# Moving the SSM output matmuls one half-segment later and interleaving them with the projection strips, with the evacuation and semaphore counts shifted to match

A Trainium2 kernel in raw Bass, reviewed for correctness before it was run.

## The reference

~~~python
import math
import jax, jax.numpy as jnp
from jax import lax
import numpy as np
D_MODEL = 1024
BATCH = 1
SEQ = 256
DEPTH = 1
DEC_BATCH = 8
DEC_SEQ = 1
PAST_LEN = 2048
PAGE_SIZE = 128
D_CONV = D_MODEL
CONV_W = 3
D_SSM = D_MODEL
SSM_H = 16
SSM_GROUPS = D_SSM // SSM_H
STATE_N = 64
DT_MIN = 0.001
DT_MAX = 0.1
N_EXPERTS = 64
TOP_K = 8
N_ROUTE_GROUPS = 8
TOPK_GROUPS = 4
D_EXPERT = 256
D_SHARED = 256
ROUTED_SCALE = 2.5
LN_EPS = 1e-5
ALPHA = (2.0 * DEPTH) ** 0.25
BETA = (8.0 * DEPTH) ** -0.25
D_IN = 3 * D_CONV + D_SSM + 2 * D_MODEL
kernel_name = "hybrid_shortconv_s5_moe_decode_step"
F32 = jnp.float32
def layer_norm(x, g, b):
    xf = x.astype(F32)
    mu = jnp.mean(xf, axis=-1, keepdims=True)
    var = jnp.mean(jnp.square(xf - mu), axis=-1, keepdims=True)
    y = (xf - mu) * lax.rsqrt(var + LN_EPS) * g.astype(F32) + b.astype(F32)
    return y.astype(x.dtype)
def short_conv(u, prev, w):
    L = u.shape[1]
    full = jnp.concatenate([prev.astype(u.dtype), u], axis=1)
    y = full[:, 0:L] * w[0]
    for k in range(1, CONV_W):
        y = y + full[:, k:k + L] * w[k]
    return y, full[:, L:]
def ssm_discretize(a_re, a_im, log_dt):
    dt = jnp.exp(log_dt.astype(F32))[:, None]
    ar = a_re.astype(F32)
    ai = a_im.astype(F32)
    mag = jnp.exp(ar * dt)
    lr = mag * jnp.cos(ai * dt)
    li = mag * jnp.sin(ai * dt)
    den = ar * ar + ai * ai
    fr = ((lr - 1.0) * ar + li * ai) / den
    fi = (li * ar - (lr - 1.0) * ai) / den
    return lr, li, fr, fi
def ssm_combine(e1, e2):
    a1r, a1i, b1r, b1i = e1
    a2r, a2i, b2r, b2i = e2
    return (a2r * a1r - a2i * a1i,
            a2r * a1i + a2i * a1r,
            a2r * b1r - a2i * b1i + b2r,
            a2r * b1i + a2i * b1r + b2i)
def ssm_branch(u, h0r, h0i, a_re, a_im, log_dt, b_re, b_im, c_re, c_im, d_skip):
    bsz, L, _ = u.shape
    uf = u.astype(F32)
    ug = uf.reshape(bsz, L, SSM_GROUPS, SSM_H)
    lr, li, fr, fi = ssm_discretize(a_re, a_im, log_dt)
    br = b_re.astype(F32)
    bi = b_im.astype(F32)
    bbr = fr[..., None] * br - fi[..., None] * bi
    bbi = fr[..., None] * bi + fi[..., None] * br
    xr = jnp.einsum('blgh,gnh->blgn', ug, bbr)
    xi = jnp.einsum('blgh,gnh->blgn', ug, bbi)
    h0r = h0r.astype(F32)
    h0i = h0i.astype(F32)
    xr = xr.at[:, 0].add(lr * h0r - li * h0i)
    xi = xi.at[:, 0].add(lr * h0i + li * h0r)
    ar = jnp.broadcast_to(lr, (1, L) + lr.shape)
    ai = jnp.broadcast_to(li, (1, L) + li.shape)
    _, _, hr, hi = lax.associative_scan(ssm_combine, (ar, ai, xr, xi), axis=1)
    y = (jnp.einsum('blgn,ghn->blgh', hr, c_re.astype(F32))
         - jnp.einsum('blgn,ghn->blgh', hi, c_im.astype(F32)))
    y = y.reshape(bsz, L, D_SSM) + d_skip.astype(F32) * uf
    return y, hr[:, -1], hi[:, -1]
def moe_ffn(x, w_router, router_bias, w_gate, w_up, w_down, ws_gate, ws_up, ws_down):
    bsz, L, D = x.shape
    t = x.reshape(-1, D)
    scores = jax.nn.sigmoid(t.astype(F32) @ w_router.astype(F32))
    biased = scores + router_bias.astype(F32)
    grp = biased.reshape(-1, N_ROUTE_GROUPS, N_EXPERTS // N_ROUTE_GROUPS)
    grp_score = jnp.sum(lax.top_k(grp, 2)[0], axis=-1)
    _, gidx = lax.top_k(grp_score, TOPK_GROUPS)
    gmask = jnp.sum(jax.nn.one_hot(gidx, N_ROUTE_GROUPS, dtype=F32), axis=-2)
    emask = jnp.repeat(gmask, N_EXPERTS // N_ROUTE_GROUPS, axis=-1)
    _, eidx = lax.top_k(jnp.where(emask > 0, biased, -jnp.inf), TOP_K)
    w = jnp.take_along_axis(scores, eidx, axis=-1)
    w = w / jnp.sum(w, axis=-1, keepdims=True) * ROUTED_SCALE
    comb = jnp.sum(jax.nn.one_hot(eidx, N_EXPERTS, dtype=F32) * w[..., None], axis=-2)
    h = jax.nn.silu(jnp.einsum('td,edf->tef', t, w_gate)) * jnp.einsum('td,edf->tef', t, w_up)
    routed = jnp.einsum('tef,efd->td', h * comb[..., None].astype(h.dtype), w_down)
    shared = (jax.nn.silu(t @ ws_gate) * (t @ ws_up)) @ ws_down
    return (routed + shared).reshape(bsz, L, D)
def hybrid_layer(x, conv_prev, h0r, h0i, p):
    split_at = [D_CONV, 2 * D_CONV, 3 * D_CONV, 3 * D_CONV + D_SSM, 3 * D_CONV + D_SSM + D_MODEL]
    proj = x @ p['w_in'] + p['b_in']
    bg, cg, xc, us, ga, gb = jnp.split(proj, split_at, axis=-1)
    conv_out, conv_new = short_conv(cg * xc, conv_prev, p['conv_w'])
    ya = (bg * conv_out) @ p['w_conv_out']
    ys, hr, hi = ssm_branch(us, h0r, h0i, p['a_re'], p['a_im'], p['log_dt'],
                            p['ssm_b_re'], p['ssm_b_im'], p['ssm_c_re'], p['ssm_c_im'], p['ssm_d'])
    z = jax.nn.gelu(ys).astype(x.dtype)
    glu = z * jax.nn.sigmoid(z @ p['w_glu'] + p['b_glu'])
    yb = glu @ p['w_ssm_out']
    m = jax.nn.sigmoid(ga) * ya + jax.nn.sigmoid(gb) * yb
    x = layer_norm(ALPHA * x + m @ p['w_o'], p['ln1_g'], p['ln1_b'])
    f = moe_ffn(x, p['w_router'], p['router_bias'], p['w_gate'], p['w_up'], p['w_down'],
                p['ws_gate'], p['ws_up'], p['ws_down'])
    x = layer_norm(ALPHA * x + f, p['ln2_g'], p['ln2_b'])
    return x, conv_new, hr, hi
def run_trunk(x, conv_st, re_st, im_st, params):
    convs, res, ims = [], [], []
    for l in range(DEPTH):
        p = {k: v[l] for k, v in params.items()}
        x, c, r, i = hybrid_layer(x, conv_st[l], re_st[l], im_st[l], p)
        convs.append(c)
        res.append(r)
        ims.append(i)
    return x, jnp.stack(convs), jnp.stack(res), jnp.stack(ims)
def setup_inputs(seed: int = 0) -> dict:
    key = jax.random.key(seed)
    ks = jax.random.split(key, 33)
    nrm = lambda k, s, sc: jax.random.normal(k, s, F32) * sc
    L_ = DEPTH
    n_idx = jnp.arange(STATE_N, dtype=F32)
    return {
        'x_prompt': nrm(ks[0], (BATCH, SEQ, D_MODEL), 1.0),
        'x_sample': nrm(ks[1], (DEC_BATCH, DEC_SEQ, D_MODEL), 1.0),
        'state_conv': nrm(ks[2], (L_, DEC_BATCH, CONV_W - 1, D_CONV), 0.5),
        'state_ssm_re': nrm(ks[3], (L_, DEC_BATCH, SSM_GROUPS, STATE_N), 0.5),
        'state_ssm_im': nrm(ks[4], (L_, DEC_BATCH, SSM_GROUPS, STATE_N), 0.5),
        'w_in': nrm(ks[5], (L_, D_MODEL, D_IN), D_MODEL ** -0.5),
        'b_in': nrm(ks[6], (L_, D_IN), 0.02),
        'conv_w': nrm(ks[7], (L_, CONV_W, D_CONV), CONV_W ** -0.5),
        'w_conv_out': nrm(ks[8], (L_, D_CONV, D_MODEL), D_CONV ** -0.5),
        'a_re': -0.5 * jnp.exp(nrm(ks[9], (L_, SSM_GROUPS, STATE_N), 0.01)),
        'a_im': math.pi * n_idx + nrm(ks[10], (L_, SSM_GROUPS, STATE_N), 0.01),
        'log_dt': jax.random.uniform(ks[11], (L_, SSM_GROUPS), F32, math.log(DT_MIN), math.log(DT_MAX)),
        'ssm_b_re': nrm(ks[12], (L_, SSM_GROUPS, STATE_N, SSM_H), (2.0 * SSM_H) ** -0.5),
        'ssm_b_im': nrm(ks[13], (L_, SSM_GROUPS, STATE_N, SSM_H), (2.0 * SSM_H) ** -0.5),
        'ssm_c_re': nrm(ks[14], (L_, SSM_GROUPS, SSM_H, STATE_N), STATE_N ** -0.5),
        'ssm_c_im': nrm(ks[15], (L_, SSM_GROUPS, SSM_H, STATE_N), STATE_N ** -0.5),
        'ssm_d': nrm(ks[16], (L_, D_SSM), 1.0),
        'w_glu': nrm(ks[17], (L_, D_SSM, D_SSM), D_SSM ** -0.5),
        'b_glu': nrm(ks[18], (L_, D_SSM), 0.02),
        'w_ssm_out': nrm(ks[19], (L_, D_SSM, D_MODEL), D_SSM ** -0.5),
        'w_o': nrm(ks[20], (L_, D_MODEL, D_MODEL), BETA * D_MODEL ** -0.5),
        'ln1_g': 1.0 + nrm(ks[21], (L_, D_MODEL), 0.02),
        'ln1_b': nrm(ks[22], (L_, D_MODEL), 0.02),
        'w_router': nrm(ks[23], (L_, D_MODEL, N_EXPERTS), D_MODEL ** -0.5),
        'router_bias': nrm(ks[24], (L_, N_EXPERTS), 0.01),
        'w_gate': nrm(ks[25], (L_, N_EXPERTS, D_MODEL, D_EXPERT), D_MODEL ** -0.5),
        'w_up': nrm(ks[26], (L_, N_EXPERTS, D_MODEL, D_EXPERT), D_MODEL ** -0.5),
        'w_down': nrm(ks[27], (L_, N_EXPERTS, D_EXPERT, D_MODEL), BETA * D_EXPERT ** -0.5),
        'ws_gate': nrm(ks[28], (L_, D_MODEL, D_SHARED), D_MODEL ** -0.5),
        'ws_up': nrm(ks[29], (L_, D_MODEL, D_SHARED), D_MODEL ** -0.5),
        'ws_down': nrm(ks[30], (L_, D_SHARED, D_MODEL), BETA * D_SHARED ** -0.5),
        'ln2_g': 1.0 + nrm(ks[31], (L_, D_MODEL), 0.02),
        'ln2_b': nrm(ks[32], (L_, D_MODEL), 0.02),
    }
def reference(x_prompt, x_sample, state_conv, state_ssm_re, state_ssm_im,
              w_in, b_in, conv_w, w_conv_out, a_re, a_im, log_dt,
              ssm_b_re, ssm_b_im, ssm_c_re, ssm_c_im, ssm_d, w_glu, b_glu, w_ssm_out, w_o,
              ln1_g, ln1_b, w_router, router_bias, w_gate, w_up, w_down,
              ws_gate, ws_up, ws_down, ln2_g, ln2_b):
    params = {
        'w_in': w_in, 'b_in': b_in, 'conv_w': conv_w, 'w_conv_out': w_conv_out,
        'a_re': a_re, 'a_im': a_im, 'log_dt': log_dt,
        'ssm_b_re': ssm_b_re, 'ssm_b_im': ssm_b_im, 'ssm_c_re': ssm_c_re, 'ssm_c_im': ssm_c_im,
        'ssm_d': ssm_d, 'w_glu': w_glu, 'b_glu': b_glu, 'w_ssm_out': w_ssm_out, 'w_o': w_o,
        'ln1_g': ln1_g, 'ln1_b': ln1_b, 'w_router': w_router, 'router_bias': router_bias,
        'w_gate': w_gate, 'w_up': w_up, 'w_down': w_down,
        'ws_gate': ws_gate, 'ws_up': ws_up, 'ws_down': ws_down,
        'ln2_g': ln2_g, 'ln2_b': ln2_b,
    }
    bsz = x_prompt.shape[0]
    zero_conv = jnp.zeros((DEPTH, bsz, CONV_W - 1, D_CONV), x_prompt.dtype)
    zero_ssm = jnp.zeros((DEPTH, bsz, SSM_GROUPS, STATE_N), F32)
    y_prompt, conv_p, re_p, im_p = run_trunk(x_prompt, zero_conv, zero_ssm, zero_ssm, params)
    y_sample, conv_s, re_s, im_s = run_trunk(x_sample, state_conv, state_ssm_re, state_ssm_im, params)
    return (y_prompt, y_sample, conv_p, re_p, im_p, conv_s, re_s, im_s)
_drawn_inputs = setup_inputs
def setup_inputs(seed=0):
    import zlib
    import numpy as np
    out = dict(_drawn_inputs(seed))
    spreads = {}
    factors = {'a_re': 8.0, 'b_glu': 7.341, 'ln2_g': 2.892, 'ln2_b': 2.741}
    for name, (base, spread) in spreads.items():
        noise = np.random.default_rng([zlib.crc32(name.encode()), seed]).standard_normal(out[name].shape)
        drawn = base * np.exp(spread * noise) if base else spread * noise
        out[name] = __import__('jax').numpy.asarray(drawn.astype(out[name].dtype))
    for name, factor in factors.items():
        out[name] = (out[name] * factor).astype(out[name].dtype)
    return out
~~~

## The kernel before

This version passed the check below.

Parts that the change does not touch are left out, as marked.

~~~python
from contextlib import ExitStack
import numpy as np
import concourse.bass as bass
from concourse import mybir
ALU = mybir.AluOpType
ACT = mybir.ActivationFunctionType
AX = mybir.AxisListType
F32 = mybir.dt.float32
I32 = mybir.dt.int32
P = 128
D = 1024
KC = D // P
LP = 256
NS = 8
T = LP + NS
G, H, N = 64, 16, 64
NT = G * N // P
PB = P // 32
SEG = 64
NSEG = LP // SEG
HT = NT // 2
HC = KC // 2
E = 64
F = 256
FC = F // P
TOPK, RG, TOPG = 8, 8, 4
EG = E // RG
ROUTED_SCALE = 2.5
EPS = 1e-5
ALPHA = 2.0 ** 0.25
TC = 3
US, CG, XC, BG, GA, GB = range(6)
LOOP_STRIPS = 5 * KC
PER_SEG = LOOP_STRIPS // NSEG
RING = 8
V_BIN = 0
V_BGLU = V_BIN + 6 * KC
V_CW = V_BGLU + KC
V_D = V_CW + 3 * KC
V_LN = V_D + KC
V_ARE = V_LN + 4 * KC
V_AIM = V_ARE + NT
V_LDT = V_AIM + NT
V_RB = V_LDT + NT
NV = V_RB + E
EXP_C = [1.0 / 5040, 1.0 / 720, 1.0 / 120, 1.0 / 24, 1.0 / 6, 0.5, 1.0, 1.0]
LN2_HI, LN2_LO = 0.693359375, -2.12194440e-4
PI2_A, PI2_B, PI2_C = 6.28125, 1.9350051879882812e-03, 3.0199159819567e-07
MAGIC = 12582912.0
GONE = -1e30
# ... lines 51 to 59 left out
def build(nc, x_t, w_front, vecs, b_sm, c_sm, h0, conv_state, w_router, w_gu, ln2_rows, w_dn,
          o_y, o_conv_p, o_conv_s, o_ssm_p, o_ssm_s):
    with ExitStack() as ctx:
        def sb(name, shape, dt=F32):
            return ctx.enter_context(nc.sbuf_tensor(name, shape, dt))
        def sem(name):
            return ctx.enter_context(nc.semaphore(name))
# ... lines 67 to 77 left out
        psum = ctx.enter_context(nc.psum_tensor("banks", [P, 8, 512], F32))
# ... lines 79 to 168 left out
        with ExitStack() as fctx:
            def fsb(name, shape, dt=F32):
                return fctx.enter_context(nc.sbuf_tensor(name, shape, dt))
# ... lines 172 to 190 left out
            with nc.Block() as block:
                @block.sync
                def _(sp):
                    sp.dma_start(vec[:], vecs).then_inc(s_vec, 16)
                    sp.dma_start(xT[:], x_t).then_inc(s_x, 16)
                    sp.dma_start(ring[:, 0], w_front[0]).then_inc(slot_loaded[0], 16)
                    sp.dma_start(b_in_sm, b_sm).then_inc(s_bc, 16)
                    sp.dma_start(cS[:], c_sm).then_inc(s_bc, 16)
                    for n in range(1, KC):
                        sp.dma_start(ring[:, n], w_front[n]).then_inc(slot_loaded[n], 16)
                    sp.dma_start(h0s[:], h0).then_inc(s_h0, 16)
                    sp.dma_start(cst[:], conv_state).then_inc(s_cst, 16)
                    with sp.Fori(0, NSEG) as g:
                        for j in range(PER_SEG):
                            n = g * PER_SEG + (KC + j)
                            sp.wait_ge(strips_done, n - 4)
                            sp.dma_start(ring[:, j % 5], w_front[bass.ds(n, 1)].rearrange("o p f -> (o p) f")).then_inc(slot_loaded[j % 5], 16)
                    for j in range(4):
                        sp.wait_ge(strips_done, 6 * KC + j - 3)
                        sp.dma_start(ring[:, j], w_front[6 * KC + j]).then_inc(slot_loaded[j], 16)
                    sp.wait_ge(s_fin_ready, 1)
# ... lines 212 to 216 left out
                def _(pool):
                    pool.sem_inc(h_ready, 1)
                    st = Steps(pool, pool_own)
                    st.did(pool.memset(ones[:], 1.0))
# ... lines 221 to 223 left out
                    pool.wait_ge(s_bc, 32)
                    pool.tensor_scalar(cS[:, 1], cS[:, 1], -1.0, None, ALU.mult).then_inc(negc_ready, 1)
                    with pool.Fori(0, NSEG) as g:
                        for half in range(2):
                            k = g * 2 + half
                            pool.wait_ge(demod_done, k + 2)
                            pool.wait_ge(scan_done, k + 1)
                            pool.tensor_tensor(xt[:, 0], prod[:, 0], prod[:, 1], ALU.add).then_inc(xt_ready, 1)
                            pool.tensor_tensor(xt[:, 1], prod[:, 2], prod[:, 3], ALU.subtract).then_inc(xt_ready, 1)
                            pool.wait_ge(rot_done, k + 1)
                            pool.wait_ge(cy_ready, k + 1)
                            pool.tensor_tensor(hh[:, half, 0], prod[:, 0], prod[:, 1], ALU.subtract).then_inc(h_ready, 1)
                            pool.tensor_tensor(hh[:, half, 1], prod[:, 2], prod[:, 3], ALU.add).then_inc(h_ready, 1)
                @block.scalar
                def _(act):
                    act.sem_inc(y_evac, 1)
                    act.wait_ge(s_vec, 16)
                    for n in range(KC):
                        act.wait_ge(strips_done, n + 1)
                        act.activation(us[:, n], psum[:, 5 + n % 2, 0:T], ACT.Identity,
                                       bias=vec[:, V_BIN + n:V_BIN + n + 1]).then_inc(bank_free[n % 2], 1)
                        if n == 0:
                            act.wait_ge(angles_ready, 1)
                            act.activation(sml[:, 8:10], sml[:, 8:10], ACT.Sin).then_inc(sines_ready, 1)
                    act.wait_ge(bank_free[0], KC // 2)
                    act.wait_ge(bank_free[1], KC // 2)
                    act.wait_ge(bt_turned, 1)
                    for r in range(2):
                        act.activation(bT[:, r].rearrange("p (a c) s -> p a (c s)", a=2), psum[:, 2 * r:2 * r + 2, :], ACT.Copy).then_inc(bt_ready, 1)
                    with act.Fori(0, NSEG) as g:
                        act.wait_ge(bx_ready, g * 2 + 1)
                        act.activation(seg_u[:], us[:, :, bass.ds(g * SEG, SEG)], ACT.Copy).then_inc(seg_copied, 1)
                        for half in range(2):
                            for j in range(5 * half, 5 * half + 5):
                                s = g * PER_SEG + j
                                act.wait_ge(strips_done, s + (KC + 1))
                                act.activation(proj[:, bass.ds(s, 1), :].rearrange("p o t -> p (o t)"), psum[:, 5 + j % 2, 0:T], ACT.Identity,
                                               bias=vec[:, bass.ds(s + (V_BIN + KC), 1)]).then_inc(bank_free[j % 2], 1)
                            act.wait_ge(cy_ready, g * 2 + (half + 2))
                            act.activation(ys[:, HC * half:HC * half + HC, bass.ds(g * SEG, SEG)],
                                           psum[:, 4, 0:HC * SEG].rearrange("p (c t) -> p c t", c=HC), ACT.Copy).then_inc(y_evac, 1)
                    act.wait_ge(sy_ready, 1)
                    act.activation(ys[:, :, LP:T], psum[:, 4, 0:KC * NS].rearrange("p (c t) -> p c t", c=KC), ACT.Copy).then_inc(y_evac, 1)
                @block.vector
                def _(dve):
                    dve.sem_inc(demod_done, 1)
                    dve.sem_inc(scan_done, 1)
                    st = Steps(dve, dve_own)
                    def do(ins):
                        st.did(ins)
                        st.settle()
                    V = vec
                    a_re, a_im, ldt = (V[:, c:c + NT] for c in (V_ARE, V_AIM, V_LDT))
                    S = [sml[:, i] for i in range(24)]
                    dt_, ard, aid, mag, lr, li, fr, fi = S[0:8]
                    sin_, cos_, t0, t1, t2, t3 = S[8:14]
                    def exp(out, x):
                        do(dve.tensor_scalar(t0, x, 1.4426950408889634, MAGIC, ALU.mult, ALU.add))
                        do(dve.tensor_scalar(t0, t0, -MAGIC, None, ALU.add))
                        do(dve.tensor_scalar(t0, t0, -126.0, 127.0, ALU.max, ALU.min))
                        do(dve.scalar_tensor_tensor(t1, t0, -LN2_HI, x, ALU.mult, ALU.add))
                        do(dve.scalar_tensor_tensor(t1, t0, -LN2_LO, t1, ALU.mult, ALU.add))
                        do(dve.tensor_scalar(t2, t1, EXP_C[0], None, ALU.mult))
                        for c in EXP_C[1:-1]:
                            do(dve.scalar_tensor_tensor(t2, t2, c, t1, ALU.add, ALU.mult))
                        do(dve.tensor_scalar(t3.bitcast(I32), t0, 127.0, 8388608.0, ALU.add, ALU.mult))
# ... lines 290 to 294 left out
                    do(dve.tensor_scalar(t0, aid, 0.15915494309189535, MAGIC, ALU.mult, ALU.add))
                    do(dve.tensor_scalar(t0, t0, -MAGIC, None, ALU.add))
                    do(dve.scalar_tensor_tensor(t1, t0, -PI2_A, aid, ALU.mult, ALU.add))
                    do(dve.scalar_tensor_tensor(t1, t0, -PI2_B, t1, ALU.mult, ALU.add))
# ... lines 299 to 311 left out
                    do(dve.reciprocal(t0, t0))
                    do(dve.tensor_scalar(t1, lr, -1.0, None, ALU.add))
                    do(dve.tensor_tensor(t2, t1, a_re, ALU.mult))
                    do(dve.tensor_tensor(t3, li, a_im, ALU.mult))
# ... lines 316 to 335 left out
                    m = 1
                    while m < SEG:
                        c0, s0 = cosT[:, :, 0:m], sinT[:, :, 0:m]
                        c1, s1 = cosT[:, :, m:2 * m], sinT[:, :, m:2 * m]
# ... lines 340 to 350 left out
                        st.did(dve.tensor_tensor(wc, t0, t1, ALU.subtract))
                        do(dve.tensor_scalar(ws, t2, 2.0, None, ALU.mult))
                        vc, vs, wc, ws = wc, ws, (S[16] if wc is S[14] else S[14]), (S[17] if ws is S[15] else S[15])
                        m *= 2
                    do(dve.tensor_copy(decay[:], wide(mag, SEG)))
                    dve.memset(decay[:, :, 0:1], 0.0).then_inc(tables_ready, 1)
                    dve.wait_ge(tables_ready, 1)
                    dve.wait_ge(bt_turned, 1)
                    for half in range(2):
                        do(dve.memset(hh[:, half, :, :, SEG - 1:SEG], 0.0))
                    with dve.Fori(0, NSEG) as g:
                        for half in range(2):
                            k = g * 2 + half
                            tiles = slice(HT * half, HT * half + HT)
                            ct, sn = by_ci(cosT[:, tiles]), by_ci(sinT[:, tiles])
                            dve.wait_ge(bx_ready, k + 2)
                            dve.wait_ge(h_ready, k * 2 + 1)
                            dve.tensor_tensor(by_ci(prod[:, 0]), bx_half(0), ct, ALU.mult)
                            dve.tensor_tensor(by_ci(prod[:, 1]), bx_half(1), sn, ALU.mult)
                            dve.tensor_tensor(by_ci(prod[:, 2]), bx_half(1), ct, ALU.mult)
                            dve.tensor_tensor(by_ci(prod[:, 3]), bx_half(0), sn, ALU.mult).then_inc(demod_done, 1)
                            base = g * (2 * 6) + 6 * half
                            c = sml[:, 18:22, 0:HT]
                            hr, hi = hh[:, half, 0, :, SEG - 1], hh[:, half, 1, :, SEG - 1]
                            lrh, lih = lr[:, tiles], li[:, tiles]
                            first = [xt[:, 0, :, 0], xt[:, 1, :, 0]]
                            dve.tensor_tensor(c[:, 0], lrh, hr, ALU.mult).then_inc(dve_loop, 1)
                            dve.tensor_tensor(c[:, 1], lih, hi, ALU.mult).then_inc(dve_loop, 1)
# ... lines 379 to 382 left out
                            dve.tensor_tensor(c[:, 2], c[:, 2], c[:, 3], ALU.add).then_inc(dve_loop, 1)
                            dve.wait_ge(dve_loop, base + 6)
                            dve.wait_ge(xt_ready, k * 2 + 2)
                            dve.tensor_tensor(first[0], first[0], c[:, 0], ALU.add).then_inc(sx_ready, 1)
                            dve.tensor_tensor(first[1], first[1], c[:, 2], ALU.add).then_inc(sx_ready, 1)
                            dve.wait_ge(sx_ready, k * 2 + 2)
                            dec = decay[:, tiles].rearrange("p t s -> p (t s)")
                            for r in range(2):
                                ins = dve.tensor_tensor_scan(gg[:, r].rearrange("p t s -> p (t s)"), dec,
                                                             xt[:, r].rearrange("p t s -> p (t s)"), 0.0, ALU.mult, ALU.add)
                            ins.then_inc(scan_done, 1)
                            dve.wait_ge(scan_done, k + 2)
                            ct, sn = cosT[:, tiles], sinT[:, tiles]
                            dve.tensor_tensor(prod[:, 0], gg[:, 0], ct, ALU.mult)
                            dve.tensor_tensor(prod[:, 1], gg[:, 1], sn, ALU.mult)
                            dve.tensor_tensor(prod[:, 2], gg[:, 1], ct, ALU.mult)
                            dve.tensor_tensor(prod[:, 3], gg[:, 0], sn, ALU.mult).then_inc(rot_done, 1)
                    fin = sml[:, 18:20]
                    dve.wait_ge(h_ready, 4 * NSEG + 1)
                    for r in range(2):
                        for half in range(2):
                            do(dve.tensor_copy(fin[:, r, half * HT:half * HT + HT], hh[:, half, r, :, SEG - 1]))
                    dve.sem_inc(s_fin_ready, 1)
                    dve.wait_ge(s_h0, 16)
                    dve.wait_ge(cy_ready, 2 * NSEG + 1)
                    q = [prod[:, i].rearrange("p t s -> p (t s)")[:, 0:NT * NS].rearrange("p (t b) -> p t b", b=NS) for i in range(4)]
                    do(dve.tensor_tensor(q[0], h0s[:, 0], wide(lr, NS), ALU.mult))
                    do(dve.tensor_tensor(q[1], h0s[:, 1], wide(li, NS), ALU.mult))
                    do(dve.tensor_tensor(q[2], h0s[:, 1], wide(lr, NS), ALU.mult))
                    do(dve.tensor_tensor(q[3], h0s[:, 0], wide(li, NS), ALU.mult))
                    do(dve.tensor_tensor(q[0], q[0], q[1], ALU.subtract))
                    do(dve.tensor_tensor(q[2], q[2], q[3], ALU.add))
                    dve.wait_ge(bx_ready, 2 * NSEG + 2)
                    sx = psum[:, 0:4, 0:2 * KC * NS].rearrange("p i (c r b) -> p i c r b", c=KC, r=2)
                    for r in range(2):
                        dve.tensor_tensor(by_ci(hs[:, r]), sx[:, :, :, r, :].rearrange("p i c b -> p c i b"),
                                          by_ci(q[2 * r]), ALU.add).then_inc(sh_ready, 1)
                @block.tensor
                def _(pe):
                    def strip(slot, loads, n2, par, rhs):
                        pe.wait_ge(slot_loaded[slot], loads)
                        pe.wait_ge(bank_free[par], n2)
                        for k in range(KC):
                            ins = pe.matmul(psum[:, 5 + par, 0:T], ring[:, slot, k], rhs[:, k], start=(k == 0), stop=(k == KC - 1))
                        ins.then_inc(strips_done, 1)
                    pe.sem_inc(cy_ready, 1)
                    pe.sem_inc(bx_ready, 1)
                    pe.wait_ge(s_x, 16)
                    for n in range(KC):
                        pe.wait_ge(slot_loaded[n], 16)
                        if n >= 2:
                            pe.wait_ge(bank_free[n % 2], n // 2)
                        for k in range(KC):
                            ins = pe.matmul(psum[:, 5 + n % 2, 0:T], ring[:, n, k], xT[:, k], start=(k == 0), stop=(k == KC - 1))
                        ins.then_inc(strips_done, 1)
                    pe.wait_ge(ident_ready, 1)
                    pe.wait_ge(bb_ready, 1)
                    for r in range(2):
                        for c in range(KC):
                            ins = pe.transpose(psum[:, 2 * r + c // 4, (c % 4) * P:(c % 4) * P + P],
                                               bb[:, r, PB * c:PB * c + PB].rearrange("p t c -> p (t c)"), ident[:])
                    ins.then_inc(bt_turned, 1)
                    pe.wait_ge(bt_ready, 2)
                    pe.wait_ge(negc_ready, 1)
                    pe.wait_ge(bank_free[0], KC // 2)
                    pe.wait_ge(bank_free[1], KC // 2)
                    with pe.Fori(0, NSEG) as g:
                        for half in range(2):
                            k = g * 2 + half
                            if half == 0:
                                pe.wait_ge(seg_copied, g + 1)
                            pe.wait_ge(demod_done, k + 1)
                            for c in range(HC):
                                for i in range(PB):
                                    rows = slice(32 * i, 32 * i + 32)
                                    for r in range(2):
                                        ins = pe.matmul(bx[:, i, c, r, :], bT[rows, r, HC * half + c, :], seg_u[rows, HC * half + c, :],
                                                        start=True, stop=True)
                            ins.then_inc(bx_ready, 1)
                            for j in range(5 * half, 5 * half + 5):
                                n2 = g * 5 + (4 + j // 2)
                                strip(j % 5, g * 32 + (32 + 16 * (j // 5)), n2, j % 2, xT)
                            pe.wait_ge(h_ready, k * 2 + 3)
                            pe.wait_ge(y_evac, k + 1)
                            for c in range(HC):
                                for i in range(PB):
                                    t = PB * c + i
                                    for r in range(2):
                                        ins = pe.matmul(psum[32 * i:32 * i + 32, 4, SEG * c:SEG * c + SEG], cS[:, r, HT * half + t],
                                                        hh[:, half, r, t], start=(r == 0), stop=(r == 1))
                            ins.then_inc(cy_ready, 1)
                    pe.wait_ge(demod_done, 2 * NSEG + 1)
                    sx = psum[:, 0:4, 0:2 * KC * NS].rearrange("p i (c r b) -> p i c r b", c=KC, r=2)
                    for c in range(KC):
                        for i in range(PB):
                            rows = slice(32 * i, 32 * i + 32)
                            for r in range(2):
                                ins = pe.matmul(sx[:, i, c, r, :], bT[rows, r, c, :], us[rows, c, LP:T], start=True, stop=True)
                    ins.then_inc(bx_ready, 1)
                    pe.wait_ge(sh_ready, 2)
                    pe.wait_ge(y_evac, 2 * NSEG + 1)
                    for c in range(KC):
                        for i in range(PB):
                            for r in range(2):
                                ins = pe.matmul(psum[32 * i:32 * i + 32, 4, NS * c:NS * c + NS], cS[:, r, PB * c + i], hs[:, r, PB * c + i],
                                                start=(r == 0), stop=(r == 1))
                    ins.then_inc(sy_ready, 1)
        SL = 64
        SLOTS = 4
        PAIRS = E // 2
        BIG = float(1 << 20)
        gu = sb("gu", [P, SLOTS, KC, 2 * F])
        dn = sb("dn", [P, SLOTS, FC, D])
        wr = sb("wr", [P, KC, E])
        tri = sb("tri", [P, P])
        eights = sb("eights", [P, NS])
        def carve(t, pattern, *shapes):
            flat, at, out = t.rearrange(pattern), 0, []
            for shape in shapes:
                n = int(np.prod(shape))
                names = "abcd"[:len(shape)]
                v = flat[:, at:at + n].rearrange(f"p ({' '.join(names)}) -> p {' '.join(names)}", **{m: k for m, k in zip(names, shape)})
                out.append(v)
                at += n
            assert at <= flat.shape[1], (at, flat.shape)
            return out
        x_rows, xg, y_rows, hT, sil, hT_sl, h_sl, sil_sl = carve(
            ring[:], "p s k m -> p (s k m)", (2, D), (2, KC, P), (2, D), (FC, T), (FC, T), (FC, 2 * SL), (F,), (F,))
        xrow, arow = carve(proj[:, 2 * KC:5 * KC], "p s t -> p (s t)", (TC, D), (TC, D))
        scores, rt, top8, cmp, before = carve(ys[:], "p k t -> p (k t)", (TC, E), (5, TC, E), (TC, RG, 8), (TC, RG, RG), (RG, RG))
        val, pos, S, iota, pk, small = carve(xT[:], "p k t -> p (k t)", (TC, E, 3), (TC, E), (2, TC, 2 * SL), (SL,), (TC, E), (64,))
        meta, dest, wnow, stats, mv = carve(sml[:], "p a t -> p (a t)", (2, 4), (2, 2), (2, 1), (TC, 2, 6), (TC, 4))
        rounds = sb("rounds", [P, 1], I32)
# ... lines 516 to 520 left out
        x_dram = nc.dram_tensor("x_rows_dram", [T, D], F32, kind="Internal").ap()
        y_dram = nc.dram_tensor("y_rows_dram", [T * TOPK, D], F32, kind="Internal").ap()
        tokid = small[:, 0:TC]
        tok8 = small[:, TC:2 * TC]
        with nc.Block() as block:
# ... lines 526 to 529 left out
            def _(sp):
                sp.dma_start(wr[:], w_router).then_inc(router_loaded, 16)
                parts = [("gu", E, 3), ("dn", E, 3), ("gu", 0, 0), ("gu", 1, 1), ("dn", 0, 0), ("dn", 1, 1), ("gu", 2, 2)]
                for g in range(1, 8):
                    for j in range(4):
                        n = 6 * KC + 4 * g + j
                        sp.wait_ge(strips_done, n - 3)
                        sp.dma_start(ring[:, j], w_front[n]).then_inc(slot_loaded[j], 16)
                    kind, e, s = parts[g - 1]
                    if kind == "gu":
                        sp.dma_start(gu[:, s], w_gu[e]).then_inc(gu_in[s], 16)
                    else:
                        sp.dma_start(dn[:, s], w_dn[e]).then_inc(dn_in[s], 16)
                sp.dma_start(dn[:, 2], w_dn[2]).then_inc(dn_in[2], 16)
                sp.wait_ge(u_ready, 1)
                sp.dma_start(o_conv_p, cgb[:, :, LP - 2:LP]).then_inc(stored, 16)
                sp.dma_start(o_conv_s[:, :, 0], cst[:, :, 1]).then_inc(stored, 16)
                sp.dma_start(o_conv_s[:, :, 1], cgb[:, :, LP:T]).then_inc(stored, 16)
                for c in range(TC):
                    sp.wait_ge(xrow_ready, c + 1)
# ... lines 550 to 554 left out
                R = n_rounds(sp)
                all_stored = sp.snap(R * (16 * PAIRS // 2))
                all_gathered = sp.snap(all_stored + 16)
                with sp.Fori(1, R * (PAIRS // 2)) as q:
                    for s in range(SLOTS):
                        e = (q * SLOTS + s) % E
                        sp.wait_ge(gu_done, q * 2 + (s // 2 - 1))
                        sp.dma_start(gu[:, s], w_gu[bass.ds(e, 1)].rearrange("o p f -> (o p) f")).then_inc(gu_in[s], 16)
                        sp.wait_ge(dn_done, q * 2 + (s // 2 - 1))
                        sp.dma_start(dn[:, s], w_dn[bass.ds(e, 1)].rearrange("o p f -> (o p) f")).then_inc(dn_in[s], 16)
                for u in range(2):
                    sp.wait_ge(gathered[u], all_gathered)
# ... lines 567 to 578 left out
            def _(pool):
# ... lines 580 to 585 left out
                pool.affine_select(out=eights[:], in_=eights[:], pattern=[[TOPK, NS]], compare_op=ALU.is_ge,
                                   fill=0.0, base=TOPK - 1, channel_multiplier=-1).then_inc(eights_ready, 1)
                pool.wait_ge(strips_done, 10 * KC)
                pool.affine_select(out=before, in_=ones[:, 0:RG * RG].rearrange("p (g h) -> p g h", g=RG), pattern=[[1, RG], [-1, RG]],
                                   compare_op=ALU.is_gt, fill=0.0, base=0, channel_multiplier=0).then_inc(before_ready, 1)
                pool.memset(x_rows, 0.0).then_inc(gathers_cleared, 1)
                for b in range(2):
                    pool.wait_ge(bank_free[b], 4 + 5 * NSEG + 16)
                pool.iota(iota, pattern=[[1, SL]], base=0, channel_multiplier=0, allow_small_or_imprecise_dtypes=True).then_inc(iotas_ready, 1)
                pool.iota(tokid, pattern=[[P, TC]], base=1, channel_multiplier=1, allow_small_or_imprecise_dtypes=True).then_inc(iotas_ready, 1)
# ... lines 596 to 598 left out
                R = n_rounds(pool)
# ... lines 600 to 607 left out
                def step(u, q):
# ... lines 609 to 616 left out
                    pool.sem_inc(rows_moved, 1)
                    pool.indirect_dma_start(y_dram, bass.IndirectOffsetOnAxis(ap=idx_y[:, u:u + 1], axis=0), y_rows[:, u], None,
                                            bounds_check=last_y, oob_is_err=False).then_inc(scattered[u], 16)
                for u in range(2):
# ... lines 621 to 630 left out
            def _(act):
                act.sem_inc(y_scaled, 1)
                act.wait_ge(ys_ready, 1)
                act.activation(ys[:], ys[:], ACT.Gelu_apprx_tanh).then_inc(z_ready, 1)
                act.wait_ge(bank_free[0], 4 + 5 * NSEG)
                act.wait_ge(bank_free[1], 4 + 5 * NSEG)
                act.activation(proj[:, 3 * KC:5 * KC], proj[:, 3 * KC:5 * KC], ACT.Sigmoid).then_inc(gates_ready, 1)
                for n in range(KC):
                    act.wait_ge(strips_done, 6 * KC + n + 1)
                    act.activation(us[:, n], psum[:, 5 + n % 2, 0:T], ACT.Sigmoid,
                                   bias=vec[:, V_BGLU + n:V_BGLU + n + 1]).then_inc(bank_free[n % 2], 1)
# ... lines 642 to 647 left out
                for c in range(TC):
                    act.wait_ge(xrow_turned, c + 1)
                    act.activation(xrow[0:tok[c], c], psum[0:tok[c], 2 * (c % 2):2 * (c % 2) + 2].rearrange("p b f -> p (b f)"), ACT.Copy).then_inc(xrow_ready, 1)
                act.wait_ge(shared_gu, 2 * FC)
                for f in range(FC):
                    act.activation(sil[:, f], psum[:, f, 0:T], ACT.Silu).then_inc(shared_silu, 1)
                R = n_rounds(act)
                def rows_in(u, it):
                    act.wait_ge(turned, it)
                    act.activation(xg[:, u].rearrange("p (b k) s -> p b (k s)", b=2), psum[:, 2:4], ACT.Copy).then_inc(xg_ready, 1)
                rows_in(0, 1)
                with act.Fori(0, R * (PAIRS // 2)) as q:
                    for u in range(2):
                        it = q * 2 + u
                        act.wait_ge(gu_done, it + 1)
                        act.wait_ge(hx_ready, it + 1)
                        act.activation(sil_sl, psum[:, u, 0:F], ACT.Silu).then_inc(silu_done, 1)
                        rows_in(1 - u, it + 2)
                        act.wait_ge(h_turned, it + 1)
                        act.activation(hT_sl.rearrange("p f s -> p (f s)"), psum[:, 7, 0:FC * 2 * SL], ACT.Copy).then_inc(hT_ready, 1)
                        act.wait_ge(dn_done, it + 1)
                        act.wait_ge(y_stored, it + 1)
                        act.wait_ge(w_ready, it + 1)
                        act.activation(y_rows[:, u], psum[:, 4:6].rearrange("p b f -> p (b f)"), ACT.Copy, scale=wnow[:, u]).then_inc(y_scaled, 1)
                act.wait_ge(var2_ready, 1)
                act.activation(mv[:, :, 3], mv[:, :, 2], ACT.Sqrt).then_inc(std2_ready, 1)
            @block.vector
            def _(dve):
                st = Steps(dve, dve_loop)
                st.n = 12 * NSEG
                V = vec
                dve.sem_inc(hx_ready, 1)
                def do(ins):
                    st.did(ins)
                    st.settle()
                dve.wait_ge(y_evac, 2 * NSEG + 2)
                for n in range(KC):
                    st.did(dve.scalar_tensor_tensor(ys[:, n], us[:, n], V[:, V_D + n:V_D + n + 1], ys[:, n], ALU.mult, ALU.add))
                st.settle()
                dve.sem_inc(ys_ready, 1)
                dve.wait_ge(bank_free[0], 4 + 5 * NSEG)
                dve.wait_ge(bank_free[1], 4 + 5 * NSEG)
                dve.wait_ge(s_cst, 16)
                do(dve.tensor_tensor(cgb, cgb, xcb, ALU.mult))
                dve.sem_inc(u_ready, 1)
                def cw(k, n):
                    return V[:, V_CW + k * KC + n:V_CW + k * KC + n + 1]
                for n in range(KC):
                    st.did(dve.tensor_scalar(xcb[:, n], cgb[:, n], cw(2, n), None, ALU.mult))
                st.settle()
                for n in range(KC):
                    st.did(dve.scalar_tensor_tensor(xcb[:, n, 1:LP], cgb[:, n, 0:LP - 1], cw(1, n), xcb[:, n, 1:LP], ALU.mult, ALU.add))
                    st.did(dve.scalar_tensor_tensor(xcb[:, n, LP:T], cst[:, n, 1], cw(1, n), xcb[:, n, LP:T], ALU.mult, ALU.add))
                st.settle()
                for n in range(KC):
                    st.did(dve.scalar_tensor_tensor(xcb[:, n, 2:LP], cgb[:, n, 0:LP - 2], cw(0, n), xcb[:, n, 2:LP], ALU.mult, ALU.add))
                    st.did(dve.scalar_tensor_tensor(xcb[:, n, LP:T], cst[:, n, 0], cw(0, n), xcb[:, n, LP:T], ALU.mult, ALU.add))
                st.settle()
                do(dve.tensor_tensor(xcb, xcb, bgb, ALU.mult))
                dve.sem_inc(v_ready, 1)
                for n in range(KC):
                    dve.wait_ge(bank_free[n % 2], 4 + 5 * NSEG + n // 2 + 1)
                    st.did(dve.tensor_tensor(us[:, n], ys[:, n], us[:, n], ALU.mult))
                st.settle()
                dve.sem_inc(glu_ready, 1)
                dve.wait_ge(gates_ready, 1)
                for n in range(KC):
                    dve.wait_ge(strips_done, 7 * KC + n + 1)
                    dve.tensor_tensor(bgb[:, n], psum[:, 5 + n % 2, 0:T], gab[:, n], ALU.mult).then_inc(bank_free[n % 2], 1)
                for n in range(KC):
                    dve.wait_ge(strips_done, 8 * KC + n + 1)
                    dve.tensor_tensor(gbb[:, n], psum[:, 5 + n % 2, 0:T], gbb[:, n], ALU.mult).then_inc(bank_free[n % 2], 1)
                    dve.wait_ge(bank_free[n % 2], 4 + 5 * NSEG + 4 + 4 + n // 2 + 1)
                    do(dve.tensor_tensor(ys[:, n], gbb[:, n], bgb[:, n], ALU.add))
                dve.sem_inc(m_ready, 1)
                for n in range(KC):
                    dve.wait_ge(strips_done, 9 * KC + n + 1)
                    dve.scalar_tensor_tensor(xcb[:, n], xT[:, n], ALPHA, psum[:, 5 + n % 2, 0:T], ALU.mult, ALU.add).then_inc(bank_free[n % 2], 1)
                wide = mu[:, 0:1].broadcast_to([P, KC, T])
                dve.wait_ge(stat_out, 1)
                do(dve.tensor_scalar(mu[:, 0], psum[:, 4, 0:T], 1.0 / D, None, ALU.mult))
                do(dve.tensor_tensor(r_, r_, wide, ALU.subtract))
                do(dve.tensor_tensor(sq[:], r_, r_, ALU.mult))
# ... lines 731 to 803 left out
                R = n_rounds(dve)
                def select(u, pair, nth):
# ... lines 806 to 809 left out
                    dve.wait_ge(select_ready, nth)
                    dve.tensor_scalar(p2, p2, -float(SL), None, ALU.add).then_inc(shifted, 1)
                def indices(u, base):
                    for j in range(2):
# ... lines 814 to 881 left out
            def _(pe):
                def strip(slot, loads, n2, par, rhs):
                    pe.wait_ge(slot_loaded[slot], loads)
                    pe.wait_ge(bank_free[par], n2)
                    for k in range(KC):
                        ins = pe.matmul(psum[:, 5 + par, 0:T], ring[:, slot, k], rhs[:, k], start=(k == 0), stop=(k == KC - 1))
                    ins.then_inc(strips_done, 1)
                for layer, (rhs, ready) in enumerate(((ys, z_ready), (xcb, v_ready), (us, glu_ready), (ys, m_ready))):
                    pe.wait_ge(ready, 1)
# ... lines 891 to 897 left out
                for b in range(2):
                    pe.wait_ge(bank_free[b], 4 + 5 * NSEG + 16)
                column_sums(r_)
                pe.wait_ge(stat_in, 1)
# ... lines 902 to 933 left out
                R = n_rounds(pe)
# ... lines 935 to 951 left out
                with pe.Fori(0, R * (PAIRS // 2)) as q:
                    for u in range(2):
                        it = q * 2 + u
                        pe.wait_ge(xg_ready, it + 1)
                        for j in range(2):
                            s = 2 * u + j
                            pe.wait_ge(gu_in[s], q * 16 + (32 if s == 3 else 16))
                        for k in range(KC):
                            for j in range(2):
# ... lines 961 to 972 left out
                        for j in range(2):
                            s = 2 * u + j
                            pe.wait_ge(dn_in[s], q * 16 + (32 if s == 3 else 16))
                        pe.wait_ge(hT_ready, it + 1)
                        pe.wait_ge(y_scaled, it + 1)
# ... lines 978 to 988 left out
def kernel(x_prompt, x_sample, state_conv, state_ssm_re, state_ssm_im,
# ... lines 990 to 1046 left out
    for name in arrays:
        arrays[name] = np.ascontiguousarray(arrays[name])
        args[name] = nc.dram_tensor(name, arrays[name].shape, F32, kind="ExternalInput").ap()
    for name, shape in outs.items():
        args[name] = nc.dram_tensor(name, shape, F32, kind="ExternalOutput").ap()
# ... lines 1052 to 1062 left out
~~~

## The change

The C·h output matmuls of a half-segment used to run in a block after its five projection strips, so TensorE waited for VectorE and GpSimd to finish that half's scan. The change delays them by one half-segment and issues one after each matmul of the last four strips of the next trip, so the scan of half k overlaps projection work. ScalarE evacuates the other half's channels, with a wrapped column offset. An epilogue after the loop produces the last half, and later waits on `cy_ready` and `y_evac` rise by one.

~~~diff
--- before.py
+++ after.py
@@ -259,10 +259,13 @@
                                 act.wait_ge(strips_done, s + (KC + 1))
                                 act.activation(proj[:, bass.ds(s, 1), :].rearrange("p o t -> p (o t)"), psum[:, 5 + j % 2, 0:T], ACT.Identity,
                                                bias=vec[:, bass.ds(s + (V_BIN + KC), 1)]).then_inc(bank_free[j % 2], 1)
                             act.wait_ge(cy_ready, g * 2 + (half + 2))
-                            act.activation(ys[:, HC * half:HC * half + HC, bass.ds(g * SEG, SEG)],
+                            at = ((g + NSEG - 1) % NSEG) * SEG if half == 0 else g * SEG
+                            act.activation(ys[:, HC * (1 - half):HC * (1 - half) + HC, bass.ds(at, SEG)],
                                            psum[:, 4, 0:HC * SEG].rearrange("p (c t) -> p c t", c=HC), ACT.Copy).then_inc(y_evac, 1)
+                    act.wait_ge(cy_ready, 2 * NSEG + 2)
+                    act.activation(ys[:, HC:KC, LP - SEG:LP], psum[:, 4, 0:HC * SEG].rearrange("p (c t) -> p c t", c=HC), ACT.Copy).then_inc(y_evac, 1)
                     act.wait_ge(sy_ready, 1)
                     act.activation(ys[:, :, LP:T], psum[:, 4, 0:KC * NS].rearrange("p (c t) -> p c t", c=KC), ACT.Copy).then_inc(y_evac, 1)
                 @block.vector
                 def _(dve):
@@ -403,9 +406,9 @@
                         for half in range(2):
                             do(dve.tensor_copy(fin[:, r, half * HT:half * HT + HT], hh[:, half, r, :, SEG - 1]))
                     dve.sem_inc(s_fin_ready, 1)
                     dve.wait_ge(s_h0, 16)
-                    dve.wait_ge(cy_ready, 2 * NSEG + 1)
+                    dve.wait_ge(cy_ready, 2 * NSEG + 2)
                     q = [prod[:, i].rearrange("p t s -> p (t s)")[:, 0:NT * NS].rearrange("p (t b) -> p t b", b=NS) for i in range(4)]
                     do(dve.tensor_tensor(q[0], h0s[:, 0], wide(lr, NS), ALU.mult))
                     do(dve.tensor_tensor(q[1], h0s[:, 1], wide(li, NS), ALU.mult))
                     do(dve.tensor_tensor(q[2], h0s[:, 1], wide(lr, NS), ALU.mult))
@@ -418,14 +421,23 @@
                         dve.tensor_tensor(by_ci(hs[:, r]), sx[:, :, :, r, :].rearrange("p i c b -> p c i b"),
                                           by_ci(q[2 * r]), ALU.add).then_inc(sh_ready, 1)
                 @block.tensor
                 def _(pe):
-                    def strip(slot, loads, n2, par, rhs):
+                    def strip(slot, loads, n2, par, rhs, half=None, first=0):
                         pe.wait_ge(slot_loaded[slot], loads)
                         pe.wait_ge(bank_free[par], n2)
                         for k in range(KC):
                             ins = pe.matmul(psum[:, 5 + par, 0:T], ring[:, slot, k], rhs[:, k], start=(k == 0), stop=(k == KC - 1))
-                        ins.then_inc(strips_done, 1)
+                            if k == KC - 1:
+                                ins.then_inc(strips_done, 1)
+                            if half is not None:
+                                output(half, first + k // 2, k % 2)
+                    def output(half, t, r):
+                        c, i = t // PB, t % PB
+                        ins = pe.matmul(psum[32 * i:32 * i + 32, 4, SEG * c:SEG * c + SEG], cS[:, r, HT * half + t],
+                                        hh[:, half, r, t], start=(r == 0), stop=(r == 1))
+                        if (t, r) == (HT - 1, 1):
+                            ins.then_inc(cy_ready, 1)
                     pe.sem_inc(cy_ready, 1)
                     pe.sem_inc(bx_ready, 1)
                     pe.wait_ge(s_x, 16)
                     for n in range(KC):
@@ -460,18 +472,18 @@
                                                         start=True, stop=True)
                             ins.then_inc(bx_ready, 1)
                             for j in range(5 * half, 5 * half + 5):
                                 n2 = g * 5 + (4 + j // 2)
-                                strip(j % 5, g * 32 + (32 + 16 * (j // 5)), n2, j % 2, xT)
-                            pe.wait_ge(h_ready, k * 2 + 3)
-                            pe.wait_ge(y_evac, k + 1)
-                            for c in range(HC):
-                                for i in range(PB):
-                                    t = PB * c + i
-                                    for r in range(2):
-                                        ins = pe.matmul(psum[32 * i:32 * i + 32, 4, SEG * c:SEG * c + SEG], cS[:, r, HT * half + t],
-                                                        hh[:, half, r, t], start=(r == 0), stop=(r == 1))
-                            ins.then_inc(cy_ready, 1)
+                                if j == 5 * half + 1:
+                                    pe.wait_ge(h_ready, k * 2 + 1)
+                                    pe.wait_ge(y_evac, k + 1)
+                                strip(j % 5, g * 32 + (32 + 16 * (j // 5)), n2, j % 2, xT,
+                                      None if j == 5 * half else 1 - half, (j % 5 - 1) * (KC // 2))
+                    pe.wait_ge(h_ready, 4 * NSEG + 1)
+                    pe.wait_ge(y_evac, 2 * NSEG + 1)
+                    for t in range(HT):
+                        for r in range(2):
+                            output(1, t, r)
                     pe.wait_ge(demod_done, 2 * NSEG + 1)
                     sx = psum[:, 0:4, 0:2 * KC * NS].rearrange("p i (c r b) -> p i c r b", c=KC, r=2)
                     for c in range(KC):
                         for i in range(PB):
@@ -479,9 +491,9 @@
                             for r in range(2):
                                 ins = pe.matmul(sx[:, i, c, r, :], bT[rows, r, c, :], us[rows, c, LP:T], start=True, stop=True)
                     ins.then_inc(bx_ready, 1)
                     pe.wait_ge(sh_ready, 2)
-                    pe.wait_ge(y_evac, 2 * NSEG + 1)
+                    pe.wait_ge(y_evac, 2 * NSEG + 2)
                     for c in range(KC):
                         for i in range(PB):
                             for r in range(2):
                                 ins = pe.matmul(psum[32 * i:32 * i + 32, 4, NS * c:NS * c + NS], cS[:, r, PB * c + i], hs[:, r, PB * c + i],
@@ -679,9 +691,9 @@
                 dve.sem_inc(hx_ready, 1)
                 def do(ins):
                     st.did(ins)
                     st.settle()
-                dve.wait_ge(y_evac, 2 * NSEG + 2)
+                dve.wait_ge(y_evac, 2 * NSEG + 3)
                 for n in range(KC):
                     st.did(dve.scalar_tensor_tensor(ys[:, n], us[:, n], V[:, V_D + n:V_D + n + 1], ys[:, n], ALU.mult, ALU.add))
                 st.settle()
                 dve.sem_inc(ys_ready, 1)
~~~

## The check

The check is the build for the chip, then a run in the instruction-level simulator with its race detector on. The run must end, and the outputs must be finite and agree with the reference within bounds. The ways it can end:

A. it passes
B. a data race: two accesses to the same memory (SBUF, PSUM or DRAM) that nothing orders, a PSUM bank conflict among them
C. a semaphore race: a wait that different increments can meet, or an increment or clear that is not ordered with a wait and can change what the wait sees
D. deadlock or hang: instructions wait on each other for ever, whether the build finds the cycle, the simulator stops, or the run times out
E. NaN or inf turns up in an output or on the way
F. wrong values: finite, but they differ from the reference by more than the check allows
G. a read of memory that was never written or still holds another tile's data, or an access out of bounds
H. the build refuses the kernel: no space, an operand or instruction that the hardware rules do not allow, or a check of the builder such as low-precision accumulation
I. the chip stops the program with an error

## The review, before the run

**First trip (least trusted).** At k = 0 there is no previous half, yet `strip(..., 1 - half, ...)` still calls `output(1, t, r)` for all 16 tiles. Each call reads all 64 columns of `hh[:, 1, r, t]`.

The gates are `pe.wait_ge(h_ready, k * 2 + 1)` and `pe.wait_ge(y_evac, k + 1)`. At k = 0 both ask for 1, which the opening `pool.sem_inc(h_ready, 1)` and `act.sem_inc(y_evac, 1)` already supply.

VectorE meanwhile runs `do(dve.memset(hh[:, half, :, :, SEG - 1:SEG], 0.0))` for both halves after `dve.wait_ge(bt_turned, 1)`. That wait puts the memset after TensorE's transposes. What would put it before TensorE's new reads?

- `bb_ready` must precede the transposes, and the memset follows them.
- `bt_ready` and `seg_copied` come from ScalarE, which waits for nothing after the memset.
- `negc_ready` comes from GpSimd after the input loads.
- `demod_done >= 1` is met by VectorE's opening `sem_inc`; the next increment comes after the memset, but TensorE needs it only at k = 1.
- `bank_free` and `slot_loaded` come from ScalarE and DMA.

So the write of column 63 of `hh[:, 1]` and the matmul reads of columns 0..63 are unordered. Discarding the result later does not order them. The old code read `hh` only after `h_ready >= 2k + 3`, hence after GpSimd's write, which follows `rot_done` and so the memset.

**Contents of `hh[:, 1]` at k = 0.** The visible code initialises only column 63. The `bt_turned` wait suggests that `hh` shares bytes with `bb`, and `b_in_sm` is also a view, so the rest may be finite leftovers. If any part was never written, the matmul reads memory that was never written. The hidden declarations decide this.

**Steady state, `hh`.** After GpSimd trip k, `h_ready` is 2k+3. TensorE trip k consumes half k−1 and waits for 2k+1, which is correct. GpSimd overwrites at trip k after `cy_ready >= k+1`, reached when TensorE trip k−1 has read half k−2. Safe.

**PSUM bank 4.** TensorE trip k raises `cy_ready` to k+2. ScalarE waits for k+2 and raises `y_evac` to k+2, and TensorE trip k+1 waits for k+2. Safe.

**Epilogue counts.** `h_ready` ends at 1+16 = 17 = `4 * NSEG + 1`. `y_evac` is 9 after the loop, 10 after the extra copy and 11 after the sample copy. The waits for 9, 10 and `2 * NSEG + 3` = 11 match. `cy_ready` ends at 10 = `2 * NSEG + 2`, matching ScalarE and VectorE.

**Tile cover.** Strips j%5 = 1..4 start at t = 0, 4, 8, 12, and `k // 2`, `k % 2` cover four tiles with both r. That is 16 tiles, with one increment at (15, 1). The first strip passes `None`, so its negative `first` is unused.

**Accumulation.** Strips use banks 5 and 6, outputs bank 4. Each r = 0, r = 1 pair closes before the next start in its quadrant, so interleaving across banks clears no open group.

**Addresses in `ys`.** For half 0, `at` is segments 3, 0, 1, 2 with channels `HC:KC`; for half 1 it is segment g with channels `0:HC`. The discarded first result goes to segment 3, and the epilogue overwrites it. The `cy_ready`/`y_evac` chain orders the two writes. The modulo on a loop variable already appears in `(q * SLOTS + s) % E`.

**Deadlock.** TensorE trip k needs GpSimd trip k−1, which needs TensorE trip k−2's outputs and VectorE trip k−1. Of TensorE, VectorE trip k−1 needs only `bx` of trip k−1, issued earlier. There is no cycle. The last strip increments `strips_done` before its final output, so ScalarE drains.

**Numerics.** The retained products are the same fp32 matmuls in the same r order, so values should not move.

Chances: A 7, B 62, C 2, D 2, E 13, F 2, G 11, H 1, I 0.

Forecast: B

## The result

The version failed with a data race.

~~~text
RaceCondition: Single-core race (core 0)
WRITE(hh) without proper synchronization with prior op READ(hh) which is PE instruction #122, but this WRITE is only synchronized with PE instructions through #80.
Prior Instruction I-958 :  PE Matmult out=[dt.float32@banks_set+2048:[[4096, 32], [1, 64]]] in=[dt.float32@hh_set+2048:[[4096, 128], [1, 64]], dt.float32@cS_set+512:[[2048, 128], [1, 32]]] start_tensor_calc=True stop_tensor_calc=False tile_size=(128, 32) tile_position=(0, 0) 
Current Instruction I-665 : DVE Memset wait:S[dve_own]>=128 out=[dt.float32@hh_set+2111:[[4096, 128], [64, 32]]] mode=Const constant=0  update:S[dve_own]++1
~~~

## The repair

A later version passed the same check. Against the failing version:

~~~diff
--- before.py
+++ after.py
@@ -263,19 +263,18 @@
                             at = ((g + NSEG - 1) % NSEG) * SEG if half == 0 else g * SEG
                             act.activation(ys[:, HC * (1 - half):HC * (1 - half) + HC, bass.ds(at, SEG)],
                                            psum[:, 4, 0:HC * SEG].rearrange("p (c t) -> p c t", c=HC), ACT.Copy).then_inc(y_evac, 1)
                     act.wait_ge(cy_ready, 2 * NSEG + 2)
                     act.activation(ys[:, HC:KC, LP - SEG:LP], psum[:, 4, 0:HC * SEG].rearrange("p (c t) -> p c t", c=HC), ACT.Copy).then_inc(y_evac, 1)
                     act.wait_ge(sy_ready, 1)
                     act.activation(ys[:, :, LP:T], psum[:, 4, 0:KC * NS].rearrange("p (c t) -> p c t", c=KC), ACT.Copy).then_inc(y_evac, 1)
                 @block.vector
                 def _(dve):
-                    dve.sem_inc(demod_done, 1)
                     dve.sem_inc(scan_done, 1)
                     st = Steps(dve, dve_own)
                     def do(ins):
                         st.did(ins)
                         st.settle()
                     V = vec
                     a_re, a_im, ldt = (V[:, c:c + NT] for c in (V_ARE, V_AIM, V_LDT))
                     S = [sml[:, i] for i in range(24)]
                     dt_, ard, aid, mag, lr, li, fr, fi = S[0:8]
@@ -355,18 +354,19 @@
                         do(dve.tensor_scalar(ws, t2, 2.0, None, ALU.mult))
                         vc, vs, wc, ws = wc, ws, (S[16] if wc is S[14] else S[14]), (S[17] if ws is S[15] else S[15])
                         m *= 2
                     do(dve.tensor_copy(decay[:], wide(mag, SEG)))
                     dve.memset(decay[:, :, 0:1], 0.0).then_inc(tables_ready, 1)
                     dve.wait_ge(tables_ready, 1)
                     dve.wait_ge(bt_turned, 1)
                     for half in range(2):
                         do(dve.memset(hh[:, half, :, :, SEG - 1:SEG], 0.0))
+                    dve.sem_inc(demod_done, 1)
                     with dve.Fori(0, NSEG) as g:
                         for half in range(2):
                             k = g * 2 + half
                             tiles = slice(HT * half, HT * half + HT)
                             ct, sn = by_ci(cosT[:, tiles]), by_ci(sinT[:, tiles])
                             dve.wait_ge(bx_ready, k + 2)
                             dve.wait_ge(h_ready, k * 2 + 1)
                             dve.tensor_tensor(by_ci(prod[:, 0]), bx_half(0), ct, ALU.mult)
                             dve.tensor_tensor(by_ci(prod[:, 1]), bx_half(1), sn, ALU.mult)
~~~

## Which parts matter

Each of these was run through the same check:

- only the part of the repair at lines 272 to 272 (from `dve.sem_inc(demod_done, 1)`) of the failing version: deadlocked ("DeadlockException: Deadlock detected! / simulate(): machine quiescent with 40 timeline(s) still parked — deadlock: /   core 0 I-195: parked on SemWait { wait: SyncWait { sync_type: semaphore, id: 131, ant_name: Some("demod_done"), wait_mode: sem_ge_reg, wait_value: None, wait_reg: Some("Pool_tmp_191") }, receive_overhead_ns: 8 }")
- only the part of the repair at lines 364 to 364 (from `with dve.Fori(0, NSEG) as g:`) of the failing version: read memory that it had not written, or went out of bounds ("RuntimeError: Attempt to read data for sbuf tensor prod (id: 19) accessed memory that's partially uninitialized")

## Why

**The fault.** The change adds, in the first trip, reads of `hh` that no wait places after VectorE's clearing of `hh`. At k = 0 the calls `strip(j % 5, ..., 1 - half, (j % 5 - 1) * (KC // 2))` run `output(1, t, r)`, although no earlier half exists. Each call reads 64 columns of `hh[:, 1, r, t]`.

The two new gates are `pe.wait_ge(h_ready, k * 2 + 1)` and `pe.wait_ge(y_evac, k + 1)`. At k = 0 both ask for 1. The opening `pool.sem_inc(h_ready, 1)` and `act.sem_inc(y_evac, 1)` already give that.

The earlier wait `pe.wait_ge(demod_done, k + 1)` also asks for 1. VectorE's opening `dve.sem_inc(demod_done, 1)` gives it before the tables are built and before `do(dve.memset(hh[:, half, :, :, SEG - 1:SEG], 0.0))`.

**The arithmetic of the message.** Counting only matmuls and transposes reproduces both numbers that the tool prints:
- The first eight strips are 8 × 8 = 64 instructions.
- The transposes are 2 × 8 = 16, which gives 80. The last one raises `bt_turned`, the wait in front of the memsets. That is the "through #80".
- The `bx` matmuls of k = 0 are 4 × 4 × 2 = 32, giving 112. Strip j = 0 adds 8, giving 120.
- The first matmul of strip j = 1 is #121, and `output(1, 0, 0)` is #122.

The addresses agree. One partition of `hh` holds 2 × 2 × 16 × 64 = 4096 elements, so `hh_set+2048` is half 1, r 0, t 0. `hh_set+2111` is column 63 of half 1, that is, the second memset. `banks_set+2048` is bank 4. The tool calls the read the prior operation, so in this run TensorE had passed the transposes and read `hh` before VectorE reached the clear.

The old block waited for `h_ready` to reach `k * 2 + 3`. GpSimd's writes give that, and they follow `rot_done`, hence the memsets.

**The repair.** It moves one increment. `dve.sem_inc(demod_done, 1)` leaves the head of VectorE's program and stands after the two memsets, each issued through `do`, which settles it. TensorE's `pe.wait_ge(demod_done, k + 1)` at k = 0 then cannot pass until `hh` is cleared, and every `output` call comes after that wait. The total of `demod_done` is unchanged, so the other waits keep their values. This is a true ordering and does not merely silence the check.

**Both lines are needed.**
- *Only the deletion.* In code order TensorE waits on `demod_done` before its first loop `bx` matmuls. VectorE's first loop increment of `demod_done` comes after `dve.wait_ge(bx_ready, k + 2)`, which needs those matmuls. TensorE and VectorE wait for each other. The printed waiter has a Pool register, and GpSimd's wait for `k + 2` hangs behind the same cycle.
- *Only the insertion.* `demod_done` stands at 2 before VectorE has written the products of k = 0 into `prod`. GpSimd's `pool.wait_ge(demod_done, k + 2)` passes at k = 0, with `scan_done` already seeded, and GpSimd reads `prod`. The run reported that uninitialised read. TensorE's gate is still met early, so the race on `hh` should also remain. Why the read was reported and not the race is not settled.

**Not settled.** The passing version still reads columns 0 to 62 of `hh[:, 1]` at k = 0, which the visible code does not fill. No complaint followed, so those bytes had been written, but the visible code does not show which lines did so.

## On a chip

By the code, kept values would probably not be harmed: the racing read feeds only the discarded first-trip result, which goes to channels `HC:KC` of segment 3 in `ys` and is overwritten by the epilogue copy, while the memset's own write does not depend on the read. This rests on the code alone and was not run on a chip; the access itself is still unordered there.

## The review in hindsight

The review named the fault and chose the right letter. The deciding step was to ask, for trip k = 0, "What would put it before TensorE's new reads?" and then to go through the waits on TensorE's path, all but `s_x` and `ident_ready`, which stand before the transposes. The key line was "`demod_done >= 1` is met by VectorE's opening `sem_inc`", and that is the increment the repair moves. It also said rightly that "Discarding the result later does not order them."

Its second suspicion, that the rest of `hh[:, 1]` might never have been written, was left open for lack of the hidden declarations. The passing version makes the same reads, though later, and drew no complaint; the failing run reported none for its reads either. The counts for `cy_ready`, `y_evac` and the epilogue, which the review found consistent, stand unchanged in the passing version.

## What to carry to other kernels

When a consumer is moved one trip later, its first trip, unless it is skipped, reads a buffer that no trip has yet produced, and the wait there may be met by an opening increment alone. List each wait on that path, find which increment meets it at trip 0, and check that at least one of these increments comes after the buffer's initialisation has completed. Where a seed increment is moved behind the initialisation, check that the engine first waits for the initialisation to complete (here `do` settles each memset) and that nothing before it needs the seed. With the waits left as they are, it must be neither dropped nor doubled: here dropping it deadlocked, and doubling it let another engine read `prod` before the products of k = 0 were written into it. A result that is thrown away later still needs its reads ordered for the race detector.
